# A change to a kernel

A Trainium2 kernel in Tile. Each change is traced through the code before it is run; then its result is given, and at the end why.

## The inputs

From the reference program:

~~~python
D_MODEL = 1024
BATCH = 1
SEQ = 256
DEPTH = 2
CHUNK = 64
Q_BLOCK = 128
D_FF = 2816
NORM_EPS = 1e-6
A_HEADS = 4
A_QK_DIM = 64
A_V_DIM = 2 * A_QK_DIM
A_WIDTH = A_HEADS * A_V_DIM
A_COLS = 3 * A_WIDTH
B_HEAD_DIM = 64
B_WIDTH = D_MODEL - A_WIDTH
B_HEADS = B_WIDTH // B_HEAD_DIM
B_DECAY_RANK = 64
B_A_RANK = 64
B_GATE_RANK = 128
B_VRES_RANK = 32
B_LN_EPS = 64e-5
B_COLS = 3 * B_WIDTH + B_DECAY_RANK + B_A_RANK + B_GATE_RANK
B_SPLITS = [B_WIDTH, 2 * B_WIDTH, 3 * B_WIDTH, 3 * B_WIDTH + B_DECAY_RANK,
            3 * B_WIDTH + B_DECAY_RANK + B_A_RANK]
EVEN_IN = A_COLS + B_COLS
C_HEADS = 4
C_QK_DIM = D_MODEL // C_HEADS
C_V_DIM = 2 * C_QK_DIM
C_QK_WIDTH = C_HEADS * C_QK_DIM
C_V_WIDTH = C_HEADS * C_V_DIM
ODD_IN = 2 * C_QK_WIDTH + 2 * C_V_WIDTH
N_EVEN = (DEPTH + 1) // 2
N_ODD = DEPTH // 2
kernel_name = 'hybrid_diffattn_rwkv7_retention_macaron'
~~~

The reference program's inputs, by name, type and shape:

~~~text
x: float32 [1, 256, 1024]
norms: float32 [2, 6, 1024]
ffn_wgu: float32 [2, 2, 1024, 5632]
ffn_wd: float32 [2, 2, 2816, 1024]
even_w_in: float32 [1, 1024, 3328]
even_w_out: float32 [1, 1024, 1024]
diff_lam: float32 [1, 4, 64]
diff_subln: float32 [1, 128]
rwkv_mu: float32 [1, 1792]
rwkv_vec: float32 [1, 7, 512]
rwkv_w_up: float32 [1, 64, 512]
rwkv_a_up: float32 [1, 64, 512]
rwkv_g_up: float32 [1, 128, 512]
rwkv_v0: float32 [0, 512]
rwkv_v_down: float32 [0, 512, 32]
rwkv_v_up: float32 [0, 32, 512]
odd_w_in: float32 [1, 1024, 6144]
odd_w_out: float32 [1, 2048, 1024]
~~~

## The kernel

This version passes the check below. Parts that the changes do not touch are left out, as marked.

~~~python
import math
from contextlib import ExitStack
import numpy as np
import concourse.bass as bass
import concourse.tile as tile
from concourse import mybir
F32 = mybir.dt.float32
F32R = mybir.dt.float32r
BF16 = mybir.dt.bfloat16
AF = mybir.ActivationFunctionType
ALU = mybir.AluOpType
AX = mybir.AxisListType
PSUM = bass.MemoryType.PSUM
P = 128
# ... lines 15 to 18 left out
EPS = 1e-6
# ... lines 20 to 24 left out
NRAW0, FIRST = 12, 56
CONSTANTS = 40
# ... lines 27 to 40 stand in the diff
SIZES = {"ffn": U_FFN, "even": U_EVEN, "odd": U_ODD}
def _columns(spec):
    at, n = {}, 0
    for name, w in spec:
        at[name] = (n, n + w)
        n += w
    return at, n
C0, C0_N = _columns([("ident", 128)])
# ... lines 49 to 54 left out
PR, PR_N = _columns(
# ... lines 56 to 86 left out
def _layout(inputs):
    a = {n: np.asarray(v) for n, v in inputs.items()}
    f = np.float32
    def cols(w, k_tiles=4):
        k, n = w.shape
        return w.reshape(-1, k_tiles, P, n).transpose(0, 2, 1, 3).reshape(-1, P, k_tiles * n)
    def ffn(l, j, i):
# ... lines 94 to 98 left out
        dn = cols(a["ffn_wd"][l, j], 2)
        out = []
        for c in range(NCH):
            out += [gu[c, 0], gu[c, 1]]
            if c:
                out.append(dn[c - 1])
        return out + [dn[NCH - 1]]
    def even():
        w, out = a["even_w_in"][0], []
        b0 = 1536
        at = {"k": b0 + 512, "r": b0, "v": b0 + 1024, "q2": 0, "k2": 512, "v2": 1024}
        for c in EVEN_ORDER:
            if c == "low":
                out += list(cols(w[:, b0 + 1536 :], 8))
            elif c in ("q2", "k2"):
                out += [cols(w[:, i : i + 256], 8)[0] for i in (at[c], at[c] + 256)]
            else:
                out += list(cols(w[:, at[c] : at[c] + 512]))
        return out + list(cols(a["even_w_out"][0], 2))
    def odd():
        w, out = a["odd_w_in"][0], []
        wo = list(cols(a["odd_w_out"][0], 2))
        def ch(c):
            return list(cols(w[:, c : c + 512]))
        def head(c):
            return list(cols(w[:, c : c + 256], 8))
        for h in range(4):
            out += ch(2048 + h * 512) + ch(4096 + h * 512)
            if h:
                out += wo[2 * h - 2 : 2 * h]
# ... lines 129 to 131 left out
        return out + wo[6:8]
    units = []
    for i, (kind, l, j) in enumerate(PLAN):
        units += ffn(l, j, i) if kind == "ffn" else even() if kind == "even" else odd()
# ... lines 136 to 145 left out
    s, _ = PR["mu_s"]
# ... lines 147 to 152 left out
    s, _ = PR["r_k"]
# ... lines 154 to 175 left out
class Trunk:
# ... lines 177 to 185 left out
        self.even_cm = tc.tile_pool(name="even", bufs=1)
        self.even_p = self.even_cm.__enter__()
        self.first_cm = tc.tile_pool(name="first", bufs=NRAW0)
        self.first_p = self.first_cm.__enter__()
        c0 = self.sb.tile([P, P + PR_N], F32, name="c0")
        self.ident, self.par = c0[:, :P], c0[:, P:]
# ... lines 192 to 202 left out
        self.pos = [0, 0]
# ... lines 204 to 210 left out
    def hx(self, b):
        return self.sb.tile([P, 512], F32R, tag=f"hx{b}", name="hx", bufs=2)
    def small(self, n, name, bufs=4):
        return self.sb.tile([P, n], F32, tag=name, name=name, bufs=bufs)
    def ps(self, tag, name="ps"):
        return self.ps_p.tile([P, 512], F32, tag=tag, name=name)
    def tp(self, name="tp"):
        return self.ps("tp", name)
# ... lines 219 to 226 left out
    def pump(self):
        nc = self.nc
        at = min(self.pos)
        lim = min(2 * self.n_units, 2 * at + (NW if at > 5 else 6))
        while self.n_split < lim:
# ... lines 232 to 236 left out
                r = (self.first_p if i < FIRST else self.raw_p).tile([P, 1024], F32, tag="raw", name="raw")
# ... lines 238 to 245 left out
            r = self.raws.pop(i)
            h = self.w_p.tile([P, 1024], F32R, tag="wh", name="wh")
            l = self.w_p.tile([P, 1024], F32R, tag="wl", name="wl")
            n = 512 if i < SPLIT else 1024
            for c in range(0, 1024, n):
                c = slice(c, c + n)
                nc.scalar.copy(out=h[:, c], in_=r[:, c])
# ... lines 253 to 259 stand in the diff
        k0 = 0 if first else 8 - n
        mm = self.nc.tensor.matmul
        for i in range(n):
            h, l = w[2 * i // n]
            c = slice(i % (n // 2) * width, (i % (n // 2) + 1) * width)
            kt = k0 + i
# ... lines 266 to 271 stand in the diff
        mm = self.nc.tensor.matmul
        for n in range(2):
            for t in range(2):
                wh, wl = w[t]
                c = slice(n * 512, n * 512 + 512)
# ... lines 277 to 283 stand in the diff
            o = ps[:, t * 256 : t * 256 + 256]
            for kt in range(8):
                h, l = w[kt // 4]
                c = slice(kt % 4 * 256 + t * P, kt % 4 * 256 + t * P + P)
# ... lines 288 to 293 stand in the diff
        mm = self.nc.tensor.matmul
        for kt in range(8):
            h, l = w[kt // 4]
            c = slice(kt % 4 * 256 + t * P, kt % 4 * 256 + t * P + P)
            both = self.xp[:, kt].rearrange("p a b t -> p (a b t)")
            mm(ps, lhsT=h[:, c], rhs=both, start=kt == 0, stop=False)
            mm(ps[:, :256], lhsT=l[:, c], rhs=both[:, :256], start=False, stop=kt == 7)
        return ps
    def joined(self, u, out):
        for t in range(2):
            ps = self.proj_parts(u, t)
# ... lines 305 to 316 stand in the diff
            nc.vector.tensor_tensor(out=hl, in0=tp[:, :256], in1=hh.bitcast(F32), op=ALU.subtract)
        else:
            nc.scalar.mul(out=hh, in_=tp[:, :256], mul=g)
            nc.vector.scalar_tensor_tensor(
                out=hl, in0=tp[:, :256], scalar=g, in1=hh.bitcast(F32), op0=ALU.mult, op1=ALU.subtract
            )
        return [v.rearrange("p (a t) -> p a t", a=2) for v in (hh, hl)]
    def power(self, v, eps, n=1, name="rs"):
        s = self.small(n, "pw_in")
        r = self.small(n, name, bufs=6)
# ... lines 327 to 343 left out
    def pre_(self, b, gi):
        nc, x = self.nc, self.x[b]
        xh, xl = self.xh[:, :, b], self.xl[:, :, b]
        for q in range(2):
            tp = self.tp()
            for i in range(4):
                kt = q * 4 + i
                nc.tensor.transpose(tp[:, i * P : (i + 1) * P], x[:, kt * P : (kt + 1) * P], self.ident)
            for i in range(4):
                kt = q * 4 + i
# ... lines 354 to 368 left out
        tp = self.tp()[:, :P]
        self.nc.tensor.matmul(tp, lhsT=rw, rhs=self.ident, start=True, stop=True)
        self.nc.scalar.copy(out=self.rsb[:, b], in_=tp)
# ... lines 372 to 377 left out
    def post(self, b, acc, gi, half, rs=None):
        with self.tc.high_priority(LIFT_POST):
            self.post_(b, acc, gi, half, rs)
    def post_(self, b, acc, gi, half, rs):
# ... lines 382 to 394 left out
        rs = self.power2(ss, EPS * s * s, "rsp")
# ... lines 396 to 400 left out
    def ffn(self, b, u, l, j):
# ... lines 402 to 405 left out
        xT, rs = self.pre(b, gi), None
        acc = None
        hT, h = {}, {}
        def turn(c):
            hT[c] = self.turn(b, h.pop(c).rearrange("p (a t) -> p a t", a=2))
        for c in range(NCH + 1):
            if c == 3:
                self.gpost(gi)
            if c < NCH and not c0 <= c < c1:
# ... lines 415 to 417 left out
                if rs is None:
                    rs = self.rstd(b)
# ... lines 420 to 434 left out
            elif c < NCH:
                if b == 0:
                    while 1 not in J:
                        yield "wait"
# ... lines 439 to 463 left out
            if acc is None:
                acc = [self.ps(f"ac{b}") for _ in range(2)]
# ... lines 466 to 478 left out
    def odd(self, b, u, l, j):
        nc, mx, S = self.nc, self.mix, self.shared
        gi = l * 3 + 1
        xT, rs = self.pre(b, gi), None
# ... lines 483 to 489 left out
        acc = None
        ms, hT = {}, {}
        def chunk():
# ... lines 493 to 496 left out
            if rs is None:
                rs = self.rstd(b)
# ... lines 499 to 502 left out
        def value(h, ps):
# ... lines 504 to 524 left out
        def turn(h, i):
            hT[h, i] = self.turn(b, ms[h].rearrange("p (a t) -> p a t", t=P)[:, 2 * i : 2 * i + 2])
        def out(h):
            nonlocal u, acc
            if acc is None:
                acc = [self.ps(f"ac{b}") for _ in range(2)]
# ... lines 531 to 538 left out
        for ps in chunk():
# ... lines 540 to 545 left out
        for ps in chunk():
            yield
        gate(0, ps)
        for c in range(2):
            for n in "qk":
                for h in (2 * c, 2 * c + 1):
                    if b == 0:
                        while "in1" not in S:
                            yield "wait"
# ... lines 555 to 590 left out
    def even(self, b, u, l, j):
        nc, mx, io = self.nc, self.mix, self.io
        gi = l * 3 + 1
        xT, rs = self.pre(b, gi), None
        self.gpost(gi)
        S = self.shared
# ... lines 597 to 609 left out
        def last_cols(parts):
            at = 0
            while at < len(parts):
# ... lines 613 to 616 left out
                at = to
        def shifted(parts, name):
            zm = T2("zm", 516).rearrange("p (a t) -> p a t", a=4)
            if b:
                first = S[f"last_{name}"]
            else:
                last = S[f"last_{name}"] = mx.tile([P, 4], F32, name=f"last_{name}")
                if name == "s":
                    V.memset(last, 0.0)
            n = len(parts)
            if b:
                V.tensor_copy(out=zm[:, :n, 0], in_=first[:, :n])
            else:
                V.memset(zm[:, :n, 0], 0.0)
            for src, mu, omu, dst, i in parts:
                r = src.shape[0]
                nc.scalar.mul(out=zm[:r, i, 1:], in_=src, mul=mu)
                V.scalar_tensor_tensor(
                    out=dst, in0=src, scalar=omu, in1=zm[:r, i, :P], op0=ALU.mult, op1=ALU.add
                )
            if not b:
                for r, c in last_cols(parts):
                    V.tensor_copy(out=last[:r, c], in_=zm[:r, c, P])
# ... lines 640 to 647 stand in the diff
                    for i in range(4)
# ... lines 649 to 661 stand in the diff
            nc.tensor.transpose(tp[:, 2 * P : 3 * P], z[:, 128:256], self.ident)
            low = T2("low")[:, : 3 * P].rearrange("p (a t) -> p a t", a=3)
            shifted(
                [
                    (tp[:64, 0:P], self.col("mu_s", 0, 64), om[:64, 8:9], low[:64, 0], 0),
                    (tp[:64, P : 2 * P], self.col("mu_s", 1, 64), om[:64, 9:10], low[:64, 1], 1),
                    (tp[:, 2 * P : 3 * P], self.col("mu_s", 2), om[:, 10:11], low[:, 2], 2),
# ... lines 669 to 671 left out
            nc.scalar.activation(out=low[:64, 0], in_=low[:64, 0], func=AF.Tanh)
            V.memset(low[64:65, 0:2], 1.0)
# ... lines 674 to 691 stand in the diff
            self.row(mu, R_MUV, 512)
            nc.gpsimd.dma_start(out=zs[1:], in_=z[: P - 1])
# ... lines 694 to 698 left out
            v = mx.tile([P, 512], F32, tag=f"rv{b}", name="rv")
# ... lines 700 to 703 left out
        def keys(i, ps):
            rsb = self.rsb.rearrange("p b t -> p (b t)")[:, None, :].to_broadcast([P, 2, 256])
            V.tensor_tensor(
                out=kT[:, 2 * i : 2 * i + 2], in0=ps.rearrange("p (a t) -> p a t", a=2), in1=rsb, op=ALU.mult
            )
        def queries(i, ps):
            if i == 0:
                for n in range(2):
                    S[f"qT{n}"] = self.hx(n).bitcast(F32).rearrange("p (a t) -> p a t", a=4)
            p = ps.rearrange("p (a b t) -> p a b t", a=2, b=2)
            for h in (2 * i, 2 * i + 1):
                for n in range(2):
                    nc.scalar.mul(out=S[f"qT{n}"][:, h], in_=p[:, h % 2, n], mul=0.125 * 4.0 ** (h + 1))
        def values(ps):
# ... lines 718 to 788 stand in the diff
            yield
    def even_constants(self):
# ... lines 791 to 796 left out
    def even_setup(self):
        nc, mx, S = self.nc, self.mix, self.shared
        V = nc.vector
        S.update(self.constants)
        om = mx.tile([P, 20], F32, name="om")
        for name, at, n in (("mu_k", 0, 4), ("mu_r", 4, 4), ("mu_s", 8, 3)):
            s = PR[name][0]
            V.tensor_scalar(
                out=om[:, at : at + n], in0=self.par[:, s : s + n], scalar1=-1.0, scalar2=1.0, op0=ALU.mult, op1=ALU.add
# ... lines 806 to 825 left out
        nl = mx.tile([P, 1], F32, name="nl")
# ... lines 827 to 830 left out
    def attention(self, b, qT, kT, rs):
        nc, mx, S = self.nc, self.mix, self.shared
        V, A, mm = nc.vector, nc.scalar, nc.tensor.matmul
        n, H = (b + 1) * P, 4 >> b
        d0 = CE["dist"][0] + 256 - n
        dist = S["ce"][:, None, d0 : d0 + n].to_broadcast([P, H, n])
        nsl = CE["nsl"][0]
        ss = self.small(4, "ss4", 2)
# ... lines 839 to 850 stand in the diff
                )
            mxv = self.small(8, "mx", 2)[:, : 2 * H].rearrange("p (m h) -> p m h", m=2)
            V.tensor_reduce(out=mxv, in_=s, axis=AX.X, op=ALU.max)
            slopes = S["ce"][:, None, nsl + h0 : nsl + h0 + H].to_broadcast([P, 2, H])
            V.tensor_tensor(out=mxv, in0=mxv, in1=slopes, op=ALU.mult)
            sm = self.small(8, "sm", 2)[:, : 2 * H].rearrange("p (m h) -> p m h", m=2)
            for m in range(2):
                for i, h in enumerate(heads):
                    A.activation(
# ... lines 860 to 862 left out
            ri = self.small(8, "ri", 2)[:, : 2 * H].rearrange("p (m h) -> p m h", m=2)
            V.reciprocal(out=ri, in_=sm)
            V.tensor_tensor(out=ri[:, 1], in0=ri[:, 1], in1=S["nl"].to_broadcast([P, H]), op=ALU.mult)
            for i in range(H):
                A.mul(out=s[:, 1, i], in_=s[:, 1, i], mul=ri[:, 1, i : i + 1])
                V.scalar_tensor_tensor(
# ... lines 869 to 877 stand in the diff
                    c = (i * (b + 1) + k) * P
# ... lines 879 to 884 stand in the diff
                    mm(
# ... lines 886 to 900 stand in the diff
        ce = lambda name: S["ce"][:, CE[name][0] : CE[name][1]]
        om = S["om"]
        ar = mx.tile([P, 4, 2, P], F32, tag=f"ar{b}", name="ar")
        be = mx.tile([P, 4, P], F32, tag=f"be{b}", name="be")
        ka = mx.tile([P, 4, P], F32, tag=f"ka{b}", name="ka")
# ... lines 906 to 913 stand in the diff
                mm(pc[:, i], lhsT=th[:, t * P : (t + 1) * P], rhs=ce("ucum"), start=True, stop=True)
            w = mx.tile([P, 2, 2, P + 1], F32, tag="w", name="w")
            wx, wi = w[:, 0], w[:, 1]
            A.activation(out=wx, in_=pc, func=AF.Exp, scale=-KW)
            A.activation(out=wi, in_=pc, func=AF.Exp, scale=KW)
            kk = self.t2("kk")[:, : 2 * P].rearrange("p (a t) -> p a t", a=2)
            for i in range(2):
                t = 2 * g + i
                A.mul(out=kk[:, i], in_=fk[:, t], mul=self.col("k_k", t))
            V.scalar_tensor_tensor(out=be[:, T], in0=ta[:, T], scalar=1.0, in1=kk, op0=ALU.add, op1=ALU.mult)
            V.tensor_tensor(out=be[:, T], in0=be[:, T], in1=wi[:, :, 1:], op=ALU.mult)
            V.tensor_tensor(out=ar[:, T, 0], in0=kk, in1=wx[:, :, :P], op=ALU.mult)
            for i in range(2):
                t = 2 * g + i
                A.activation(
                    out=ta[:, t], in_=ta[:, t], func=AF.Identity, scale=om[:, 11 + t : 12 + t],
                    bias=om[:, 15 + t : 16 + t],
                )
            V.tensor_tensor(out=ta[:, T], in0=ta[:, T], in1=fk[:, T], op=ALU.mult)
            V.tensor_tensor(out=ka[:, T], in0=ta[:, T], in1=wi[:, :, 1:], op=ALU.mult)
            V.tensor_tensor(out=ar[:, T, 1], in0=fr[:, T], in1=wx[:, :, 1:], op=ALU.mult)
            nc.gpsimd.tensor_tensor(out=fr[:, T], in0=fr[:, T], in1=ta[:, T], op=ALU.mult)
# ... lines 936 to 941 stand in the diff
                mm(pn[:, 0, i], lhsT=kk[:, i], rhs=S["ce"][:, t : t + 2 * WIDE], start=True, stop=True)
                mm(pn[:, 1, i], lhsT=fr[:, 2 * g + i], rhs=self.par[:, s : s + 2 * WIDE], start=True, stop=True)
            n4 = lambda v: v.rearrange("p (i c) -> p i c", i=2)
            n = nd[:, 4 * g : 4 * g + 4]
# ... lines 946 to 951 stand in the diff
        V, G, A, mm = nc.vector, nc.gpsimd, nc.scalar, nc.tensor.matmul
        ce = lambda name: S["ce"][:, CE[name][0] : CE[name][1]]
        ac = lambda name: self.ps(f"ac{1 - b}", name)
        if b == 0:
            work = mx.tile([P, 4, 8, 64], F32, tag="work", name="work")
            nt, xy, XP, nf = (work[:, i] for i in range(4))
        else:
            nt, xy, XP, nf, s0 = (mx.tile([P, 8, 64], F32, tag=t, name="work") for t in ("th", "ta", "fk", "fr", "w"))
        h8 = lambda ap: ap.rearrange("p (h c) -> p h c", c=64)
        h32 = lambda ap: ap.rearrange("p (h c) -> p h c", c=32)
        pair = lambda name, n: [ac(name)[:, : 4 * n].rearrange("p (h c) -> p h c", h=4) for _ in range(2)]
        m32 = lambda name: ce(name)[:, None, :].to_broadcast([P, 8, 32])
        bc = lambda ap: ap[:, :, None].to_broadcast([ap.shape[0], ap.shape[1], 64])
        lo, hi = slice(0, 64), slice(64, 128)
        halves = (lo, hi)
        Q = [slice(32 * q, 32 * q + 32) for q in range(4)]
        vh = lambda h: S[f"v{b}"][:, h * 64 : h * 64 + 64]
        heads = [(h, halves[h % 2], h // 2) for h in range(8)]
        ar, be, ka, ends, nd, bon = F
        xy = xy.rearrange("p h c -> p (h c)")
        xx, yy = h32(xy[:, :256]), h32(xy[:, 256:])
        pp = XP[:, :, :32]
        Y = mx.tile([P, 8, P], F32, name=f"inv{b}")
# ... lines 975 to 977 left out
        G.memset(XP[Q[0], :, 32:], 0.0)
        pl = pair("pl", 64)
        for h, r, i in heads:
            for c in halves:
# ... lines 982 to 988 stand in the diff
                mm(px[Q[q], h], lhsT=nt[Q[q], h, Q[q % 2]], rhs=self.ident[Q[q], Q[q]], start=True, stop=True)
# ... lines 990 to 1009 stand in the diff
                mm(p1[Q[q + 1], h], lhsT=nt[Q[q], h, 32:], rhs=xx[Q[q], h], start=True, stop=True)
# ... lines 1011 to 1016 stand in the diff
                mm(p2[Q[q], h], lhsT=pp[Q[q + 1], h], rhs=yy[Q[q + 1], h], start=True, stop=True)
        for h in range(8):
            mm(po[Q[1], h], lhsT=yy[Q[1], h], rhs=pp[Q[1], h], start=True, stop=True)
        G.tensor_copy(out=XP[Q[1], :, 32:], in_=xx[Q[1]])
        A.copy(out=XP[Q[1], :, :32], in_=po[Q[1]])
        A.copy(out=Y[Q[0], :, Q[1]], in_=p2[Q[0]])
# ... lines 1023 to 1043 stand in the diff
            return t
        p = pair("pm", P)
# ... lines 1046 to 1054 stand in the diff
                yield
            sc = self.small(4, "sc", 2)
# ... lines 1057 to 1062 stand in the diff
            mm(pr[:, h], lhsT=mt[h % 2][:, i], rhs=vh(h), start=True, stop=not b)
# ... lines 1064 to 1092 stand in the diff
            p = pair("pk", P)
            for n, src in enumerate((ka, be)):
# ... lines 1095 to 1100 stand in the diff
                mm(o, lhsT=gt[h % 2][:, i - 2 * g], rhs=vh(h), start=True, stop=False)
                if b:
# ... lines 1103 to 1109 stand in the diff
        G.tensor_tensor(out=bv, in0=h8(S[f"v{b}"]), in1=bc(bon), op=ALU.mult)
        G.tensor_tensor(out=bv, in0=bv, in1=h8(lb), op=ALU.add)
        mean = self.small(8, "mean", 2)
        V.tensor_reduce(out=mean, in_=yc, axis=AX.X, op=ALU.add)
        V.tensor_scalar(out=mean, in0=mean, scalar1=1.0 / 64, scalar2=None, op0=ALU.mult)
        V.tensor_tensor(out=yc, in0=yc, in1=bc(mean), op=ALU.subtract)
        A.activation(out=sq, in_=yc, func=AF.Square, scale=0.125)
# ... lines 1117 to 1119 left out
        V.tensor_tensor(out=yc, in0=yc, in1=bc(r8), op=ALU.mult)
        V.tensor_tensor(out=yc, in0=yc, in1=h8(lw), op=ALU.mult)
        V.tensor_tensor(out=yc, in0=yc, in1=bv, op=ALU.add)
# ... lines 1123 to 1130 stand in the diff
            yield from getattr(self, kind)(b, u, l, j)
            u += SIZES[kind]
# ... lines 1133 to 1151 stand in the diff
            bounds[n] = s[0]
            n += SIZES[s[0]]
        ends = {n: None}
        for at in bounds:
            if at:
                ends[at] = None
# ... lines 1158 to 1165 stand in the diff
            if done[b] or waits[b]:
                return False
            if b == 1:
                return pos[1] < pos[0] or done[0]
            ahead = pos[0] - pos[1]
            if pos[0] in ends and pos[0] not in after_even and ahead:
# ... lines 1172 to 1190 stand in the diff
                    if self.first_p is not None:
                        self.first_cm.__exit__(None, None, None)
                        self.first_p = None
# ... lines 1194 to 1207 stand in the diff
                        self.even_cm.__exit__(None, None, None)
                        self.even_p = None
            except StopIteration:
                done[b] = True
# ... lines 1212 to 1215 left out
def kernel(**inputs):
    import concourse.bacc as _bacc
    from concourse.bass_utils import run_bass_kernel_spmd as _run
    arrays = {f"in_{n}_dram": v for n, v in _layout(inputs).items()}
    nc = _bacc.Bacc("TRN2", target_bir_lowering=False, num_devices=1)
    io = {
        n[3:-5]: nc.dram_tensor(n, v.shape, mybir.dt.from_np(v.dtype), kind="ExternalInput").ap()
        for n, v in arrays.items()
# ... lines 1224 to 1229 left out
~~~

## The check

Each version is built for the chip and then run in the instruction-level simulator with its race detector on. The run must end, and the outputs must be finite and agree with the reference within bounds. A version can fail by a data race, a semaphore race, a deadlock, NaN or inf, wrong values, a read of memory that it has not written, or a refusal by the build. The simulator fills memory that was never written with NaN and refuses most reads of bytes that still belong to an earlier tile. Tile gives a tile its slot at its first write; tiles of one tag take their slots in the order in which the code first writes them, while other ready work may be reordered; a deadlock over slots is found when the kernel is built.

## Change 1, to the kernel above

~~~diff
--- before.py
+++ after.py
@@ -27,14 +27,11 @@
 LAG = 3
 LAG0 = (6, 12)
 WIDE = 16
-LAGS = {"even": (7, 10, 2)}
 LIFT_PRE, LIFT_POST = 300, 100
 X = (0, 1, 2)
 SPLIT = 6
 JOINT = {None: (2, 11), 0: (1, 11)}
-LIFT = (200, 600, 600)
-RATE = (1, 1, 1.15)
-LANES = (2, 1, 0)
+LIFT = 600
 U_FFN, U_EVEN, U_ODD = 3 * NCH, 17, 32
 EVEN_ORDER = ("k", "r", "low", "q2", "k2", "v", "v2")
 PLAN = [("ffn", 0, 0), ("even", 0, 0), ("ffn", 0, 1), ("ffn", 1, 0), ("odd", 1, 0), ("ffn", 1, 1)]
@@ -253,7 +250,10 @@
                 nc.vector.tensor_tensor(out=l[:, c], in0=r[:, c], in1=h[:, c].bitcast(F32), op=ALU.subtract)
             self.split.setdefault(i // 2, []).append((h, l))
             self.n_split += 1
-    def proj(self, ps, u, first, last, xT, width=512):
+    def proj(self, *a):
+        for _ in self.proj_slices(*a):
+            pass
+    def proj_slices(self, ps, u, first, last, xT, width=512):
         w = self.split[u]
         xh, xl = xT
         n = 2048 // width
@@ -266,6 +266,8 @@
             mm(ps[:, :width], lhsT=xh[:, kt, :], rhs=h[:, c], start=first and i == 0, stop=False)
             mm(ps[:, :width], lhsT=xh[:, kt, :], rhs=l[:, c], start=False, stop=False)
             mm(ps[:, :width], lhsT=xl[:, kt, :], rhs=h[:, c], start=False, stop=last and i == n - 1)
+            if i == n // 2 - 1:
+                yield "slice", 1.4
     def outp(self, acc, u, hT, first, last):
         w = self.split[u]
         hh, hl = hT
@@ -277,7 +279,7 @@
                 mm(acc[n], lhsT=hh[:, t], rhs=wh[:, c], start=first and t == 0, stop=False)
                 mm(acc[n], lhsT=hh[:, t], rhs=wl[:, c], start=False, stop=False)
                 mm(acc[n], lhsT=hl[:, t], rhs=wh[:, c], start=False, stop=last and t == 1)
-    def proj_features(self, ps, u):
+    def features_slices(self, ps, u):
         w, xh, xl = self.split[u], self.xh, self.xl
         mm = self.nc.tensor.matmul
         for t in range(2):
@@ -288,6 +290,8 @@
                 mm(o, lhsT=h[:, c], rhs=xh[:, kt], start=kt == 0, stop=False)
                 mm(o, lhsT=h[:, c], rhs=xl[:, kt], start=False, stop=False)
                 mm(o, lhsT=l[:, c], rhs=xh[:, kt], start=False, stop=kt == 7)
+                if kt == 3 or (kt == 7 and not t):
+                    yield "slice", 1.4
     def proj_parts(self, u, t):
         ps = self.ps("mm")
         w = self.split[u]
@@ -305,12 +309,12 @@
             o = out[:, t * 256 : t * 256 + 256]
             self.nc.scalar.copy(out=o, in_=ps[:, 256:])
             self.nc.vector.tensor_tensor(out=o, in0=ps[:, :256], in1=o, op=ALU.add)
-    def turn(self, b, src, g=None):
+    def turn(self, b, src, g=None, into=None):
         nc = self.nc
         tp = self.tp()
         for t in range(2):
             nc.tensor.transpose(tp[:, t * P : (t + 1) * P], src[:, t], self.ident)
-        t = self.hx(b)
+        t = self.hx(b) if into is None else into
         hh, hl = t[:, :256], t[:, 256:]
         if g is None:
             nc.scalar.copy(out=hh, in_=tp[:, :256])
@@ -640,8 +644,10 @@
         om = S["om"]
         def feature(ps, name, mu, om_at):
             z = scaled(ps, T2("z"))
+            yield 0, 1.3
+            yield from self.room(2.6)
             tp = transposes(z, 4)
-            d = mx.tile([P, 4, P], F32, tag=f"f{name}", name=f"f{name}")
+            d = mx.tile([P, 4, P], F32, tag=f"av{'kr'.index(name)}" if b else f"f{name}", name=f"f{name}")
             shifted(
                 [
                     (tp[:, i * P : (i + 1) * P], self.col(mu, i), om[:, om_at + i : om_at + i + 1], d[:, i], i)
@@ -649,13 +655,16 @@
                 ],
                 name,
             )
-            return d
+            done[name] = d
+            yield 0.45, 0
         ups = S["ups"]
         kT = S["akT"]
         done = {}
         def low_rank(ps):
             z = T2("z")
             scaled(ps[:, :256], z[:, :256])
+            yield 0, 1.1
+            yield from self.room(2.2)
             tp = self.tp()
             nc.tensor.transpose(tp[:64, 0:P], z[:, 0:64], self.ident)
             nc.tensor.transpose(tp[:64, P : 2 * P], z[:, 64:128], self.ident)
@@ -674,18 +683,29 @@
             sxg = mx.tile([P, P], F32, tag=f"sxg{b}", name="sxg")
             nc.scalar.activation(out=sxg, in_=low[:, 2], func=AF.Tanh, scale=0.5)
             V.tensor_scalar(out=sxg, in0=sxg, scalar1=0.5, scalar2=0.5, op0=ALU.mult, op1=ALU.add)
+            yield 0.35, 3.2
+            while b and "formed0" not in S:
+                yield
+            yield from self.room(1.5)
             pw = self.tp("pw")
             mm(pw, lhsT=low[:65, 0], rhs=ups[:65, 0], start=True, stop=True)
             th = mx.tile([P, 512], F32, tag="th", name="th")
             nc.scalar.activation(out=th, in_=pw, func=AF.Tanh, scale=0.5)
             V.tensor_scalar(out=th, in0=th, scalar1=1.0, scalar2=None, op0=ALU.add)
+            yield 0.9, 0
+            yield from self.room(1.5)
             pa = self.tp("pa")
             for t in range(4):
                 mm(pa[:, t * P : (t + 1) * P], lhsT=ups[:65, 1, t * P : (t + 1) * P], rhs=low[:65, 1], start=True, stop=True)
             ta = mx.tile([P, 4, P], F32, tag="ta", name="ta")
             nc.scalar.activation(out=ta.rearrange("p a b -> p (a b)"), in_=pa, func=AF.Tanh, scale=0.5)
-            F = self.rwkv_features(b, done["k"], done["r"], th, ta)
-            S[f"core{b}"] = self.spawn(2 * b, self.rwkv(b, F, sxg))
+            yield 0.9, 0
+            while "k" not in done or "r" not in done:
+                yield
+            yield 0, 1.8
+            F = yield from self.rwkv_features(b, done["k"], done["r"], th, ta)
+            S[f"formed{b}"] = True
+            yield from self.rwkv(b, F, sxg)
         def value(ps):
             z = scaled(ps, T2("z"))
             zs, mu = T2("zs"), T2("mu")
@@ -718,71 +738,61 @@
             av = mx.tile([P, 512], F32, tag=f"av{b}", name="av")
             scaled(ps, av)
             S[f"av{b}"] = av
-        steps = {
+        jobs = {
             "k": lambda ps: feature(ps, "k", "mu_k", 0),
             "r": lambda ps: feature(ps, "r", "mu_r", 4),
-            "low": low_rank, "v": value, "v2": values,
+            "low": low_rank,
         }
-        left = None
         for c in EVEN_ORDER:
             if c in ("q2", "k2"):
                 for i in range(2):
                     if b == 0:
-                        while "in1" not in S:
-                            yield "wait"
                         ps = self.ps("mm")
-                        self.proj_features(ps, u)
+                        yield from self.features_slices(ps, u)
                         (queries if c == "q2" else keys)(i, ps)
+                        self.stream_took = 1.4
+                    else:
+                        self.stream_took = 0
                     u += 1
-                    if left:
-                        left()
-                        left = None
-                    if i:
-                        done[c] = True
-                        if "k2" in done and "q2" in done:
-                            done["att"] = self.spawn(1, self.attention(b, S[f"qT{b}"], kT, rs))
+                    if i and c == "k2":
+                        att = self.spawn(1 + 3 * b, self.attention(b, S[f"qT{b}"], kT, rs), 1.5)
                     yield
                 continue
             ps = self.ps("mm")
             if c != "low":
-                self.proj(ps, u, True, False, xT)
+                yield from self.proj_slices(ps, u, True, False, xT)
+                self.stream_took = 1.4
                 u += 1
-                if left:
-                    left()
                 if rs is None:
                     rs = self.rstd(b)
                 yield
-                self.proj(ps, u, False, True, xT)
-                if f"in{b}" not in S:
+                yield from self.proj_slices(ps, u, False, True, xT)
+                if c == EVEN_ORDER[0]:
                     self.spread(b, rs)
-                    S[f"in{b}"] = True
             else:
-                self.proj(ps, u, True, True, xT, 256)
-                if left:
-                    left()
+                yield from self.proj_slices(ps, u, True, True, xT, 256)
+            self.stream_took = 1.4
             u += 1
-            def left(c=c, ps=ps):
-                done[c] = steps[c](ps)
-            if c == "low" or c == EVEN_ORDER[-1]:
-                left()
-                left = None
+            if c in jobs:
+                job = self.spawn(2 * b, jobs[c](ps))
+                if c == "low":
+                    core = S[f"core{b}"] = job
+            else:
+                with self.tc.high_priority(LIFT):
+                    (value if c == "v" else values)(ps)
             if c == EVEN_ORDER[-1]:
                 S[f"through{b}"] = True
             yield
-        att, core = done["att"], S[f"core{b}"]
         def free():
             return S["core0"]["done"] if b else "through1" in S
         acc = None
         for i, job in enumerate((att, att, core, core)):
-            while not job["done"] or (acc is None and not free()):
+            while not job["done"] or self.now < job["at"] or (acc is None and not free()):
                 yield "wait"
-            if i == 2:
-                mr = S[f"mr{b}"]
-                rest = [self.turn(b, mr[:, 2 * k : 2 * k + 2]) for k in range(2)]
-            hT = S.pop(f"att{b}{i}") if i < 2 else rest[i - 2]
             if acc is None:
                 acc = [self.ps(("mm", "ac1")[b]) for _ in range(2)]
-            self.outp(acc, u, hT, i == 0, i == 3)
+            self.outp(acc, u, S.pop(f"{'mr' if i > 1 else 'att'}{b}{i % 2}"), i == 0, i == 3)
+            self.stream_took = 2.8
             u += 1
             if i == 3:
                 self.post(b, acc, gi, False)
@@ -839,12 +849,15 @@
         ma = self.hx(b).bitcast(F32).rearrange("p (a t) -> p a t", a=4)
         for h0 in range(0, 4, H):
             heads = range(h0, h0 + H)
+            while b and f"solved{h0 // H}" not in S:
+                yield
+            yield from self.room(4.5, 2)
             sp = [self.tp("sp").rearrange("p (h k) -> p h k", h=H) for _ in range(2)]
             for i, h in enumerate(heads):
                 for m in range(2):
                     r = slice(m * 64, m * 64 + 64)
                     mm(sp[m][:, i], lhsT=qT[r, h, :], rhs=kT[r, h, :n], start=True, stop=True)
-            s = mx.tile([P, 2, H, n], F32, tag="s", name="s")
+            s = mx.tile([P, 2, H, n], F32, tag=f"inv{h0 // H}" if b else "s", name="s")
             for m in range(2):
                 V.scalar_tensor_tensor(
                     out=s[:, m], in0=sp[m], scalar=rs[:, 0:1], in1=dist, op0=ALU.mult, op1=ALU.add
@@ -869,9 +882,11 @@
                     out=s[:, 0, i], in0=s[:, 0, i], scalar=ri[:, 0, i : i + 1], in1=s[:, 1, i],
                     op0=ALU.mult, op1=ALU.add,
                 )
-            yield
-            while f"av{b}" not in S:
+            yield 1.7, 8.0
+            while f"av{b}" not in S or "pT" in S:
                 yield
+            S["pT"] = True
+            yield from self.room(1.6)
             tp = self.tp()
             for i in range(H):
                 for k in range(b + 1):
@@ -879,6 +894,8 @@
                     nc.tensor.transpose(tp[:, c : c + P], s[:, 0, i, k * P : (k + 1) * P], self.ident)
             pT = mx.tile([P, H, b + 1, P], F32, tag="pT", name="pT")
             A.copy(out=pT.rearrange("p h k t -> p (h k t)"), in_=tp)
+            yield 0.45, 1.3
+            yield from self.room(3.0)
             op = self.tp("op")[:, : H * P]
             for i, h in enumerate(heads):
                 for k in range(b + 1):
@@ -886,15 +903,19 @@
                         op[:, i * P : (i + 1) * P], lhsT=pT[:, i, k], rhs=S[f"av{k}"][:, h * P : (h + 1) * P],
                         start=k == 0, stop=k == b,
                     )
+            del S["pT"]
             A.copy(out=ma[:, h0 : h0 + H].rearrange("p h c -> p (h c)"), in_=op)
             for i, h in enumerate(heads):
                 self.sumsq(op[:, i * P : (i + 1) * P], P ** -0.5, ss[:, h : h + 1])
-            yield
+            yield 0.9, 0
         r4 = self.power(ss, EPS, 4, "r4")
         V.tensor_tensor(out=ma, in0=ma, in1=r4[:, :, None].to_broadcast([P, 4, P]), op=ALU.mult)
-        yield
+        yield 0, 5.0
         for i in range(2):
+            yield from self.room(1.6)
             S[f"att{b}{i}"] = self.turn(b, ma[:, 2 * i : 2 * i + 2], S["sub"])
+            yield 0.25, 0
+        yield 0, 1.6
     def rwkv_features(self, b, fk, fr, th, ta):
         nc, mx, S = self.nc, self.mix, self.shared
         V, mm, A = nc.vector, nc.tensor.matmul, nc.scalar
@@ -906,8 +927,10 @@
         ends = mx.tile([P, 2, 4], F32, tag=f"ends{b}", name="ends")
         nd = mx.tile([P, 8], F32, tag=f"nd{b}", name="nd")
         bon = mx.tile([P, 8], F32, tag=f"bon{b}", name="bon")
+        kks = []
         for g in range(2):
             T = slice(2 * g, 2 * g + 2)
+            yield from self.room(1.6)
             pc = self.tp("pc")[:, : 2 * (P + 1)].rearrange("p (a t) -> p a t", a=2)
             for i in range(2):
                 t = 2 * g + i
@@ -936,6 +959,11 @@
             V.tensor_copy(out=ends[:, 0, T], in_=wi[:, :, 0])
             V.tensor_copy(out=ends[:, 1, T], in_=wx[:, :, P])
             A.activation(out=kk, in_=kk, func=AF.Square)
+            kks.append(kk)
+            yield 0.45, 0.3
+        yield 0, 4.5
+        for g, kk in enumerate(kks):
+            yield from self.room(1.2)
             pn = self.tp("pn")[:, : 8 * WIDE].rearrange("p (n i c) -> p n i c", n=2, i=2)
             for i in range(2):
                 t, s = CE["ind"][0], PR["r_k"][0] + 2 * (2 * g + i)
@@ -946,6 +974,7 @@
             V.tensor_scalar(out=n4(n), in0=pn[:, 0, :, :2], scalar1=1e-24, scalar2=-2.0, op0=ALU.max, op1=ALU.mult)
             V.reciprocal(out=n, in_=n)
             V.tensor_copy(out=n4(bon[:, 4 * g : 4 * g + 4]), in_=pn[:, 1, :, :2])
+            yield 0.9, 0
         return ar, be, ka, ends, nd, bon
     def rwkv(self, b, F, sxg):
         nc, mx, S = self.nc, self.mix, self.shared
@@ -982,7 +1011,7 @@
                 mm(pl[h % 2][c, i], lhsT=be[r, i, c], rhs=ar[r, i, 0, c], start=True, stop=True)
         for q in range(2):
             V.tensor_tensor(out=nt[:, q::2], in0=pl[q], in1=bc(nd[:, q::2]), op=ALU.mult)
-        yield
+        yield 0.8, 1.6
         px = h32(ac("px")[:, :256])
         for h in range(8):
             for q in range(4):
@@ -990,20 +1019,21 @@
         V.tensor_tensor(out=xx, in0=px, in1=m32("m1"), op=ALU.mult)
         V.tensor_tensor(out=xx, in0=xx, in1=m32("eye"), op=ALU.add)
         V.transpose(out=yy, in_=xx)
-        yield
+        yield 0.7, 1.9
         for b2 in (2, 4, 8, 16):
             p1 = h32(ac("p1")[:, :256])
             for h in range(8):
                 for q in range(4):
                     mm(p1[Q[q], h], lhsT=nt[Q[q], h, Q[q % 2]], rhs=xx[Q[q], h], start=True, stop=True)
             V.tensor_tensor(out=pp, in0=p1, in1=m32(f"m{b2}"), op=ALU.mult)
+            yield 0.66, 0.9
             p2 = h32(ac("p2")[:, :256])
             for h in range(8):
                 for q in range(4):
                     mm(p2[Q[q], h], lhsT=pp[Q[q], h], rhs=yy[Q[q], h], start=True, stop=True)
             V.tensor_tensor(out=yy, in0=p2, in1=yy, op=ALU.add)
             V.transpose(out=xx, in_=yy)
-            yield
+            yield 0.66, 1.5
         p1 = h32(ac("p1")[:, :256])
         for h in range(8):
             for q in (0, 2):
@@ -1011,6 +1041,7 @@
         A.copy(out=pp[Q[1]], in_=p1[Q[1]])
         V.tensor_copy(out=pp[Q[3]], in_=p1[Q[3]])
         G.tensor_copy(out=XP[Q[0], :, :32], in_=xx[Q[0]])
+        yield 0.3, 0.9
         p2, po = h32(ac("p2")[:, :256]), h32(ac("p2")[:, :256])
         for h in range(8):
             for q in (0, 2):
@@ -1023,21 +1054,23 @@
         V.tensor_copy(out=Y[Q[2], :, Q[3]], in_=p2[Q[2]])
         for q in (2, 3, 0, 1):
             G.tensor_copy(out=Y[Q[q], :, Q[q]], in_=yy[Q[q]])
+        yield 0.6, 0.3
         po = pair("po", 64)
         for h, r, i in heads:
             mm(po[h % 2][lo, i], lhsT=be[r, i, lo], rhs=ar[r, i, 0, hi], start=True, stop=True)
         for q in range(2):
             V.tensor_tensor(out=nf[lo, q::2], in0=po[q][lo], in1=bc(nd[lo, q::2]), op=ALU.mult)
-        yield
+        yield 0.8, 1.6
         p1 = h8(ac("p1"))
         for h in range(8):
             mm(p1[hi, h], lhsT=nf[lo, h], rhs=XP[lo, h], start=True, stop=True)
         A.copy(out=XP[hi], in_=p1[hi])
+        yield 0.9, 1.2
         p2 = h8(ac("p2"))
         for h in range(8):
             mm(p2[lo, h], lhsT=XP[hi, h], rhs=Y[hi, h, hi], start=True, stop=True)
         V.tensor_copy(out=Y[lo, :, hi], in_=p2[lo])
-        yield
+        yield 0.9, 0
         def masked(p, mask):
             t = mx.tile([P, 4, P], F32, tag=f"gram{b}", name="gram", bufs=2)
             V.tensor_tensor(out=t, in0=p, in1=mask[:, None, :].to_broadcast([P, 4, P]), op=ALU.mult)
@@ -1046,9 +1079,20 @@
         for h, r, i in heads:
             mm(p[h % 2][:, i], lhsT=ka[r, i], rhs=ar[r, i, 0], start=True, stop=True)
         mt = [masked(q, ce("mk")[:, :P]) for q in p]
-        yield
+        yield 1.7, 0 if b else 1.0
+        if not b:
+            bt = []
+            for src, t in ((be, nf), (ka, XP)):
+                pt = ac("pt")
+                for i in range(4):
+                    nc.tensor.transpose(pt[:, i * P : i * P + P], src[:, i], self.ident)
+                t = t.rearrange("p h c -> p (h c)")
+                A.copy(out=t, in_=pt)
+                bt.append(t.rearrange("p (a c) -> p a c", a=4))
+            yield 0.9, 0.5
         while f"v{b}" not in S:
             yield
+        yield 0, 1.0
         if b:
             G.memset(s0, 0.0)
             while "st" not in S:
@@ -1057,6 +1101,7 @@
             V.tensor_tensor(out=sc, in0=S["ends0"][:, 1], in1=ends[:, 0], op=ALU.mult)
             for q, r in enumerate(halves):
                 V.tensor_tensor(out=s0[r, q::2], in0=S["st"][r], in1=bc(sc[r]), op=ALU.mult)
+            yield 0, 1.8
         R, Z = nt, xy.rearrange("p (h c) -> p h c", c=64)
         pr = h8(ac("pr"))
         for h, _, i in heads:
@@ -1064,29 +1109,22 @@
             if b:
                 mm(pr[:, h], lhsT=ar[:, i, 0], rhs=s0[:, h], start=False, stop=True)
         A.copy(out=R, in_=pr)
-        yield
+        yield 1.8 * (b + 1), 1.3
         pz = h8(ac("pz"))
         for h, _, _ in heads:
             mm(pz[:, h], lhsT=Y[:, h], rhs=R[:, h], start=True, stop=True)
+        S[f"solved{b}"] = True
         V.tensor_tensor(out=Z, in0=pz, in1=bc(nd), op=ALU.mult)
-        yield
+        yield 1.8, 1.4
         if not b:
             st = mx.tile([P, 4, 64], F32, tag="st", name="st")
-            bt = []
-            for src in (be, ka):
-                pt = ac("pt")
-                for i in range(4):
-                    nc.tensor.transpose(pt[:, i * P : i * P + P], src[:, i], self.ident)
-                t = mx.tile([P, 4, P], F32, tag=f"gram{b}", name="bt", bufs=2)
-                A.copy(out=t.rearrange("p a b -> p (a b)"), in_=pt)
-                bt.append(t)
             pst = h8(ac("pst")[:, :256])
             for h, r, i in heads:
                 mm(pst[r, i], lhsT=bt[0][:, i, r], rhs=Z[:, h], start=True, stop=False)
                 mm(pst[r, i], lhsT=bt[1][:, i, r], rhs=vh(h), start=False, stop=True)
             A.copy(out=st, in_=pst)
             S["st"], S["ends0"] = st, ends
-            yield
+            yield 1.9, 0
         yc, bv, sq = nt, XP, nf
         groups = (slice(0, 4), slice(4, 8))
         for g, T in enumerate(groups):
@@ -1095,6 +1133,7 @@
                 for h, r, i in heads[T]:
                     mm(p[h % 2][:, 2 * n + i - 2 * g], lhsT=src[r, i], rhs=ar[r, i, 1], start=True, stop=True)
             gt = [masked(q, ce("mk")[:, 1:]) for q in p]
+            yield 1.8, 1.9
             py = h8(ac("py")[:, :256])
             for h, _, i in heads[T]:
                 o = py[:, h - 4 * g]
@@ -1103,7 +1142,7 @@
                     mm(o, lhsT=ar[:, i, 1], rhs=s0[:, h], start=False, stop=False)
                 mm(o, lhsT=gt[h % 2][:, 2 + i - 2 * g], rhs=Z[:, h], start=False, stop=True)
             A.copy(out=yc[:, T], in_=py)
-            yield
+            yield 1.8 + 0.9 * b, 0
         lw, lb = self.t2("lnw"), self.t2("lnb")
         self.row(lw, R_LNW, 512)
         self.row(lb, R_LNB, 512)
@@ -1123,8 +1162,14 @@
         pg = ac("pg")
         mm(pg, lhsT=sxg, rhs=S["ups"][:, 2], start=True, stop=True)
         V.tensor_tensor(out=yc, in0=h8(pg), in1=yc, op=ALU.mult)
-        S[f"mr{b}"] = yc.rearrange("p (a h) c -> p a (h c)", a=4)
-        yield
+        mr = yc.rearrange("p (a h) c -> p a (h c)", a=4)
+        yield 0.9, 8.5
+        for i in range(2):
+            yield from self.room(1.6)
+            t = mx.tile([P, 512], F32R, tag=f"gram{b}", name="mr", bufs=2)
+            S[f"mr{b}{i}"] = self.turn(b, mr[:, 2 * i : 2 * i + 2], None, t)
+            yield 0.25, 0
+        yield 0, 1.6
     def block(self, b):
         u = 0
         for kind, l, j in self.plan:
@@ -1133,19 +1178,31 @@
         for q, e in enumerate((self.nc.sync, self.nc.scalar)):
             c = slice(q * 512, q * 512 + 512)
             e.dma_start(out=self.out[b * P : (b + 1) * P, c], in_=self.x[b][:, c])
-    def spawn(self, lane, gen):
-        job = {"gen": gen, "done": False}
-        self.lanes[lane].append(job)
+    def spawn(self, rank, gen, lag=0.0):
+        job = {"gen": gen, "rank": rank, "at": self.now + self.stream_took + lag, "done": False}
+        self.jobs.append(job)
         return job
-    def step_lanes(self):
-        for i in LANES:
-            lane = self.lanes[i]
-            self.credit[i] = min(self.credit[i] + RATE[i], 4.0) if lane else 0.0
-            while lane and self.credit[i] >= 1:
-                self.credit[i] -= 1
-                with self.tc.high_priority(LIFT[i]):
-                    if next(lane[0]["gen"], "end") == "end":
-                        lane.pop(0)["done"] = True
+    def room(self, hold, n=1):
+        while sorted(self.tp_free)[n - 1] > self.now:
+            yield
+        for _ in range(n):
+            self.tp_free = [self.tp_free[1], self.now + hold]
+    def step_jobs(self):
+        for job in sorted(self.jobs, key=lambda j: j["rank"]):
+            if job["at"] > self.now:
+                continue
+            with self.tc.high_priority(LIFT):
+                said = next(job["gen"], "end")
+            if said is None:
+                continue
+            if said == "end":
+                job["done"] = True
+                self.jobs.remove(job)
+            else:
+                self.now += said[0]
+                job["at"] = self.now + said[1]
+            return True
+        return False
     def run(self):
         bounds, n = {}, 0
         for s in self.plan:
@@ -1158,8 +1215,7 @@
         starts = list(bounds)
         n_u = n
         gens, done, pos = [self.block(0), self.block(1)], [False, False], self.pos
-        self.lanes = [[], [], []]
-        self.credit = [0.0] * 3
+        self.jobs, self.now, self.tp_free, self.stream_took, order_cm = [], 0.0, [0.0, 0.0], 0.0, None
         waits = [False, False]
         after_even = {at + SIZES["even"] for at, kind in bounds.items() if kind == "even"}
         def ready(b):
@@ -1172,19 +1228,27 @@
                 return False
             lag = LAG
             for at, kind in bounds.items():
-                if kind in LAGS and LAGS[kind][0] <= pos[0] - at < LAGS[kind][1]:
-                    lag = LAGS[kind][2]
-                elif at == 0 and kind == "ffn" and pos[0] < LAG0[1]:
+                if at == 0 and kind == "ffn" and pos[0] < LAG0[1]:
                     lag = 1 + pos[0] // LAG0[0]
             return ahead < lag
+        sizes = {"low": 1, "out": 4}
+        turns, at = [], next(at for at, kind in bounds.items() if kind == "even")
+        for c in EVEN_ORDER + ("out",):
+            n = sizes.get(c, 2)
+            turns += [0, 1] * 2 if c in ("q2", "k2") else [0] * n + [1] * n
         while not all(done):
             self.pump()
-            order = (0, 1) if ready(0) else (1,) if ready(1) else ()
-            if not order:
-                waits = [False, False]
+            even = at <= pos[1] < at + SIZES["even"] and pos[0] >= at and (pos[0] > at or order_cm is not None)
+            if even and self.step_jobs():
+                continue
+            if even:
+                b = turns[pos[0] + pos[1] - 2 * at]
+            else:
                 order = (0, 1) if ready(0) else (1,) if ready(1) else ()
-                self.step_lanes()
-            b = order[0]
+                if not order:
+                    waits = [False, False]
+                    order = (0, 1) if ready(0) else (1,) if ready(1) else ()
+                b = order[0]
             if pos[b] in bounds:
                 kind = bounds[pos[b]]
                 if kind != "ffn" and self.mix is None:
@@ -1194,14 +1258,27 @@
                     self.mix_cm = self.tc.tile_pool(name=f"mix_{kind}", bufs=1)
                     self.mix = self.mix_cm.__enter__()
                     self.shared = {}
+                    if kind == "even":
+                        order_cm = self.tc.manual_schedule(engines={mybir.EngineType.PE})
+                        order_cm.__enter__()
             try:
-                if next(gens[b]) == "wait":
-                    waits[b] = True
+                said = next(gens[b])
+                if said == "wait":
+                    if even:
+                        self.now = max(self.now + 0.1, min((j["at"] for j in self.jobs), default=0.0))
+                    else:
+                        waits[b] = True
                     continue
+                if said is not None:
+                    self.now += said[1]
+                    continue
+                self.now += self.stream_took
                 pos[b] += 1
                 waits = [False, False]
-                self.step_lanes()
                 if self.mix is not None and b == 1 and bounds.get(pos[1], "ffn") == "ffn" and pos[1] in ends:
+                    if order_cm is not None:
+                        order_cm.__exit__(None, None, None)
+                        order_cm = None
                     self.mix_cm.__exit__(None, None, None)
                     self.mix = None
                     if self.even_p is not None:
~~~

### Trace

**1. The diff, in order.**
- Constants: `LAGS`, `RATE` and `LANES` go, and `LIFT` becomes the scalar 600.
- `proj` wraps a new generator `proj_slices`. `proj_features` becomes `features_slices`. Both yield `("slice", 1.4)`.
- `turn` gains `into`.
- `feature` and `low_rank` become generators. Block 1's features move to tags `av0`/`av1`. `low_rank` runs straight on into `rwkv_features` and `rwkv`.
- The even stream spawns jobs and drops its waits on `in1`.
- `attention`: guard `solved*`, flag `pT`, and for b=1 `s` moves into tags `inv0`/`inv1`.
- `rwkv_features`: the `pn` matmuls move behind both `pc` groups, and two `kk` tiles are kept.
- `rwkv`: `bt` moves from `gram0` into `nf`/`XP`, and `mr` halves go into `gram{b}` as F32R.
- `run`: simulated clock, `turns`, jobs, `room`, and `manual_schedule` on PE for the even phase.

**2. Does `turns` match the yields?** Sizes over `EVEN_ORDER` plus out are 2+2+1+2+2+2+2+4 = 17 per block, equal to `U_EVEN` = 17. The index `pos[0] + pos[1] - 2 * at` runs 0 to 33. Slice tuples take `continue` before `pos[b] += 1`, so they do not count. At the first trip `order_cm` is None, so `ready` picks block 0, which creates `mix` and enters `manual_schedule`; after that `order_cm is not None` makes `even` true at pos (at, at). That block 0 waits there for block 1 rests on the `return False` under `if pos[0] in ends ...`. The last trip gives pos[1] = at+17, and `order_cm` exits before `mix_cm`. `at` inside `ready` is local, so the outer value survives.

**3. Is `in1` still covered?** `features_slices` reads `self.xh` for both blocks and `keys` reads `rsb` of both. The turns are k:0,0,1,1, r:0,0,1,1, low:0,1, then q2. Block 1's `pre` and its `spread` (now under `c == EVEN_ORDER[0]`) precede q2 by program order. `att` of block 1 is spawned in block 1's second k2 turn, after block 0's `keys(1)`. Covered.

**4. The `av0`/`av1` reuse.** `tag=f"av{'kr'.index(name)}" if b` puts fk1 in av0 and fr1 in av1, 512 floats each, as `av` is. `values(0)` writes av0 and has no test of `formed1`. If it were emitted before `rwkv_features(1)`, av0 would wait for readers behind later PE work, while PE runs in program order: a deadlock if PE work that needs av0 stands ahead of that work. The clock must be run by hand.
- k0 ends at 5.6; its job steps finish at 7.45. k1 job finishes at 13.5, r0 19.55, r1 25.6.
- low0 spawns at 27.0 and low1 at 30.15. `core0` writes `pw` at 34.2 and `pa` at 35.1, then first `pc` at 38.35, second 40.2, `at` 46.1.
- `pn` at 48.1 and 49.0, so `formed0` is set at about 49.0. `core1` then passes `"formed0" not in S`: `pw` 50.7, `pa` 51.6, `pc` 56.2 and 58.7, `at` 65.3.
- `att0` starts at 66.3 and holds both tp entries until 70.8. `core1` gets `room` near 72.1: `pn` 73.0 and 74.6, then `formed1`.
- The stream is then in the second unit of v for block 0. v of block 1 and v2 of block 0 are still to come.

So all readers of fk1 and fr1 are emitted about two and a half units of v and more ahead of `values(0)`. The clock is deterministic, so the order holds at build. No cycle.

**5. Other tag reuse by block 1's core.** `th`, `ta`, `fk`, `fr`, `w` are taken for work after `formed1`. th1/ta1 are consumed by features(1); tags fk and fr now hold only block 0's features, consumed by `formed0`. Every earlier reader is already emitted.

**6. `inv0`/`inv1` as `s`.** Y is [P,8,128] = 1024 floats; `s` at b=1 is 2·2·256 = 1024. The last reads of Y are the `pz` matmuls, emitted before `S[f"solved{b}"] = True`. `while b and f"solved{h0 // H}" not in S` holds the tile until then; h0//H is 0 and 1. Closed.

**7. `kk` kept twice.** `t2`'s buffer count is left out. With even one buffer, kk of g=1 waits for `pn` of g=0; that needs the squared kk0 and fr of g=0, neither depending on kk1. PE order is pc0, pc1, pn0, pn1; pc1 leaves its bank through `w`, whose old readers need only g=0. No cycle between the two `kk` tiles, other `t2` tiles left aside.

**8. low0 against low1, same question.** low1's transposes (31.9) precede `pw0` (34.2). Were `low` single-buffered, low1's tp bank would stay held until pa0 reads low0; pw0 and pa0 share the second bank in turn, as `th` and `ta` drain it. `tp_free` has two entries, which agrees with two banks. It proceeds.

**9. `bt` in `nf`/`XP`.** nf was last read by the `p1` matmul and XP by `p1`/`p2`, all emitted before. The new A.copy writes come from PSUM on ScalarE, which is legal. Next writers are `yc, bv, sq = nt, XP, nf`, after `pst` has read `bt`. R uses nt and Z uses xy, so nothing tramples them. Slices `bt[0][:, i, r]` keep their shape.

**10. `gram{b}`, two slots.** mt takes two, read by `pr`; gt of g=0 two, read by `py`; gt of g=1 two; then the two `mr` tiles, 512 words as before. Each pair's readers are emitted before the next pair's first write. `turn` writes hh and hl before `outp` reads; names `mr{b}{i}` match `S.pop(f"{'mr' if i > 1 else 'att'}{b}{i % 2}")`.

**11. pT and hx.** `"pT"` is set before the tile and deleted after the `op` matmuls, so two attentions never interleave on that slot. hx{b} with two slots holds qT then ma; the first att turn takes qT's slot, the second needs ma's, and ma's last readers are that same turn's transposes, ahead of its write.

**12. Output phase.** Block 0 takes `mm` after `through1`; block 1 takes `ac1` after core0 is done. `core1` waits for `st` from core0 and v1, both earlier. On "wait" the clock moves by at least 0.1, so `room` and `at` always expire. While out0 runs, pos[0]-pos[1] reaches 3 before the fourth step, so `self.split[u]` needs NW ≥ 8; NW is left out, and `NW if at > 5 else 6` only suggests it exceeds 6.

**13. Engine legality and ordering.** The moved transposes and matmuls use the same operand kinds. The Trainium skill (PSUM page) makes two engines on one bank × quadrant an error; separate tp/ac tiles with tracked dependencies keep them apart. Single-bank accumulation groups in `features_slices` finish t=0 before t=1 starts, and the yields, those inside a group at `kt == 3` included, let in only matmuls and transposes to other tiles.

**14. Weighing.** No fault closes on the printed lines. The riskiest new access is `values(0)` writing av0 over fk1, closed by the clock order in step 4 rather than by a guard. Left over are NW, `t2` and any hidden caller of `proj_features`. Forecast: the version should pass, with deadlock the likeliest failure if it does not.

Verdict before the run: it passes the check (chance of passing: 80 in 100).

### Result

The version passed the check. It also gave the right result on a Trainium2 chip.

## Why change 1 passed

A near version deadlocked:

~~~text
DeadlockException: Deadlock detected!
Tile fk_2065 (needed by I-2069, InstTensorScalarPtr from kernel.py::639) is waiting for a slot of tag 'fk' (without tag= or offset=, a tile's tag is its name) of pool 'mix_even' (bufs=1); all of that tag's slots are held by fk_1982.
Tile fr_2183 (needed by I-2187, InstTensorScalarPtr from kernel.py::639) is waiting for a slot of tag 'fr' (without tag= or offset=, a tile's tag is its name) of pool 'mix_even' (bufs=1); all of that tag's slots are held by fr_2108.
[cut]
~~~

From that version to this one (the hunks that bear on the fault; 9 others are left out):

~~~diff
--- before.py
+++ after.py
@@ -649,5 +648,5 @@
             yield from self.room(2.6)
             tp = transposes(z, 4)
-            d = mx.tile([P, 4, P], F32, tag=f"f{name}", name=f"f{name}")
+            d = mx.tile([P, 4, P], F32, tag=f"av{'kr'.index(name)}" if b else f"f{name}", name=f"f{name}")
             shifted(
                 [
@@ -686,4 +685,6 @@
             V.tensor_scalar(out=sxg, in0=sxg, scalar1=0.5, scalar2=0.5, op0=ALU.mult, op1=ALU.add)
             yield 0.35, 3.2
+            while b and "formed0" not in S:
+                yield
             yield from self.room(1.5)
             pw = self.tp("pw")
@@ -704,4 +705,5 @@
             yield 0, 1.8
             F = yield from self.rwkv_features(b, done["k"], done["r"], th, ta)
+            S[f"formed{b}"] = True
             yield from self.rwkv(b, F, sxg)
         def value(ps):
~~~

The easiest place to break is block 1's `feature`. Under `turns` the emission order is k of blocks 0 and 1, r of blocks 0 and 1, then low. Block 0's features are last read in `rwkv_features(0)`, which comes after low's transposes, `pw`, `pa` and `pc`, all on `tp` tiles. The line that keeps it right is `tag=f"av{'kr'.index(name)}" if b else f"f{name}"`: block 1's tiles go into slots not yet taken by `values`.

The near version kept `tag=f"f{name}"` for both blocks. Its message shows `fk_2065` waiting on `fk_1982` and `fr_2183` on `fr_2108`, each with bufs=1. Until those tiles are written, block 1's k and r transposes keep their `tp` tiles. Likely both `tp` slots are then held (two by `tp_free`; the pool's line is left out), so low's work, which would free `fk` and `fr`, cannot start. The message shows each one-slot tag still held by block 0's tile; Tile releases a tile's slot only after all accesses to that tile, its readers included.

`while b and "formed0" not in S` guards the one-slot `th` and `ta` likewise. The wait of `values(0)` on av0 closes because `rwkv_features(1)` is emitted earlier. A run of each hunk alone: not run.

The trace in hindsight. The forecast was right. Step 4 decided it: its clock, recounted from 5.6 through 7.45, 13.5, 19.55, 25.6, 27.0, 30.15 and 38.35 to `formed0` at 49.0, agrees with the code. It asked only whether the new av0 tenant blocks `values(0)`; why `fk` and `fr` could not serve both blocks was never asked, and step 5 only touches it. Steps 7, 8 and 12 rest on left-out buffer counts (`t2`, `low`, NW); the pass settles that these do not break this build.

To carry over. When emission of two blocks is interleaved under a fixed PE order, check for each one-slot tag that the first block's last reader can run before the second block's write, counting the PSUM tiles the waiting write keeps held.
